# A change to a kernel

A Trainium2 kernel in Tile. Each change is traced through the code before it is run; then its result is given, and at the end why.

## The inputs

From the reference program:

~~~python
D_MODEL = 1024
BATCH = 1
SEQ = 1024
DEPTH = 1
SSD_EXPAND = 2
SSD_D_INNER = SSD_EXPAND * D_MODEL
SSD_HEAD_DIM = 64
SSD_N_HEADS = SSD_D_INNER // SSD_HEAD_DIM
SSD_N_GROUPS = 4
SSD_HEADS_PER_GROUP = SSD_N_HEADS // SSD_N_GROUPS
SSD_D_STATE = 128
SSD_CONV_WIDTH = 4
SSD_CHUNK = 128
SSD_CONV_DIM = SSD_D_INNER + 2 * SSD_N_GROUPS * SSD_D_STATE
DT_MIN = 1e-3
DT_MAX = 1e-1
SC_WIDTH = D_MODEL
SC_CONV_WIDTH = 3
N_BRANCHES = 2
D_FF = 2816
FFN_CONV_WIDTH = 3
EPS = 1e-6
IN_SPLIT_SIZES = (SSD_D_INNER, SSD_CONV_DIM, SSD_N_HEADS,
                  SC_WIDTH, SC_WIDTH, SC_WIDTH, N_BRANCHES * D_MODEL)
D_IN_PROJ = sum(IN_SPLIT_SIZES)
kernel_name = "hybrid_ssd_shortconv_adaln_block"
_drawn_inputs = setup_inputs
def setup_inputs(seed: int = 0) -> dict:
    key = jax.random.key(seed)
    ks = jax.random.split(key, 32)
    f32 = jnp.float32
    def dense(k, fan_in, fan_out, scale=1.0):
        return jax.random.normal(k, (DEPTH, fan_in, fan_out), f32) * (scale * fan_in ** -0.5)
    def gain(k, n):
        return 1.0 + 0.05 * jax.random.normal(k, (DEPTH, n), f32)
    def small(k, shape, s=0.02):
        return s * jax.random.normal(k, shape, f32)
    u = jax.random.uniform(ks[8], (DEPTH, SSD_N_HEADS), f32)
    dt0 = jnp.exp(u * (np.log(DT_MAX) - np.log(DT_MIN)) + np.log(DT_MIN))
    dt_bias = dt0 + jnp.log(-jnp.expm1(-dt0))
    a_log = jnp.log(jax.random.uniform(ks[9], (DEPTH, SSD_N_HEADS), f32, 1.0, 16.0))
    return {
        "x": jax.random.normal(ks[0], (BATCH, SEQ, D_MODEL), f32),
        "c": jax.random.normal(ks[1], (BATCH, D_MODEL), f32),
        "ada_w": dense(ks[2], D_MODEL, 6 * D_MODEL, 0.5),
        "ada_b": small(ks[3], (DEPTH, 6 * D_MODEL)),
        "mix_pre_g": gain(ks[4], D_MODEL),
        "mix_post_g": gain(ks[5], D_MODEL),
        "w_in": dense(ks[6], D_MODEL, D_IN_PROJ),
        "ssd_conv_w": jax.random.normal(ks[7], (DEPTH, SSD_CONV_WIDTH, SSD_CONV_DIM), f32) * SSD_CONV_WIDTH ** -0.5,
        "ssd_conv_b": small(ks[10], (DEPTH, SSD_CONV_DIM)),
        "ssd_dt_bias": dt_bias,
        "ssd_a_log": a_log,
        "ssd_d": 1.0 + 0.1 * jax.random.normal(ks[11], (DEPTH, SSD_N_HEADS), f32),
        "ssd_norm_g": gain(ks[12], SSD_D_INNER),
        "w_ssd_out": dense(ks[13], SSD_D_INNER, D_MODEL),
        "sc_conv_w": jax.random.normal(ks[14], (DEPTH, SC_CONV_WIDTH, SC_WIDTH), f32) * SC_CONV_WIDTH ** -0.5,
        "w_sc_out": dense(ks[15], SC_WIDTH, D_MODEL),
        "w_o": dense(ks[16], D_MODEL, D_MODEL),
        "ffn_pre_g": gain(ks[17], D_MODEL),
        "ffn_post_g": gain(ks[18], D_MODEL),
        "w_up": dense(ks[19], D_MODEL, 2 * D_FF),
        "ffn_conv_w": jax.random.normal(ks[20], (DEPTH, FFN_CONV_WIDTH, 2 * D_FF), f32) * FFN_CONV_WIDTH ** -0.5,
        "ffn_conv_b": small(ks[21], (DEPTH, 2 * D_FF)),
        "w_down": dense(ks[22], D_FF, D_MODEL),
    }
def setup_inputs(seed=0):
    import zlib
    import numpy as np
    out = dict(_drawn_inputs(seed))
    spreads = {}
    factors = {'mix_post_g': 3.4,
     'ssd_conv_b': 8.0,
     'ssd_d': 4.643,
     'ssd_norm_g': 6.223,
     'ffn_pre_g': 2.99,
     'ffn_post_g': 3.975,
     'ffn_conv_b': 7.261}
    for name, (base, spread) in spreads.items():
        noise = np.random.default_rng([zlib.crc32(name.encode()), seed]).standard_normal(out[name].shape)
        drawn = base * np.exp(spread * noise) if base else spread * noise
        out[name] = __import__('jax').numpy.asarray(drawn.astype(out[name].dtype))
    for name, factor in factors.items():
        out[name] = (out[name] * factor).astype(out[name].dtype)
    return out
~~~

## The kernel

This version passes the check below. Parts that the changes do not touch are left out, as marked.

~~~python
from contextlib import ExitStack
import concourse.bass as bass
import concourse.tile as tile
from concourse import mybir
from concourse.masks import make_identity
from concourse._compat import with_exitstack
F32 = mybir.dt.float32
F32R = mybir.dt.float32r
BF16 = mybir.dt.bfloat16
AF = mybir.ActivationFunctionType
ALU = mybir.AluOpType
P = 128
T = 1024
D = 1024
KT = D // P
NG = 4
# ... lines 17 to 25 left out
]
@with_exitstack
def hybrid_kernel(ctx: ExitStack, tc: tile.TileContext, x, pack, ada_w, w_in,
                  w_ssd, w_sc, w_o, w_up, w_down, out):
    nc = tc.nc
    V, S, G, PE, SY = nc.vector, nc.scalar, nc.gpsimd, nc.tensor, nc.sync
    const = ctx.enter_context(tc.tile_pool(name="const", bufs=1))
    rawp = ctx.enter_context(tc.tile_pool(name="rawp", bufs=4))
    ev = ctx.enter_context(tc.tile_pool(name="ev", bufs=4))
    qp = ctx.enter_context(tc.tile_pool(name="qp", bufs=10))
    act = ctx.enter_context(tc.tile_pool(name="act", bufs=36))
    small = ctx.enter_context(tc.tile_pool(name="small", bufs=4))
    dram = ctx.enter_context(tc.tile_pool(name="dram", bufs=1, space=bass.MemoryType.DRAM))
    class Scope:
        def __init__(self):
            self.es = ExitStack()
        def pool(self, name, bufs, **kw):
            return self.es.enter_context(tc.tile_pool(name=name, bufs=bufs, **kw))
        def psum(self, name, bufs):
            return self.pool(name, bufs, space=bass.MemoryType.PSUM)
        def close(self):
            self.es.close()
    cur = {}
    def evt(name):
        return ev.tile([P, T], F32, tag="ev", name=name)
    def qt(name):
        return qp.tile([P, 512], F32, tag="q", name=name)
    def bank(name):
        return cur["sp"].tile([P, 512], F32, tag="sp", name=name)
    npack = sum(n for _, n in PACK)
    pk = const.tile([P, npack], F32, name="pk")
    SY.dma_start(pk, pack)
    cv = {}
    off = 0
    for nm, n in PACK:
        cv[nm] = pk[:, off:off + n]
        off += n
    ident = const.tile([P, P], F32, name="ident")
    make_identity(nc, ident)
    ones = const.tile([P, P], F32, name="ones")
    G.memset(ones, 1.0)
    nhalf = const.tile([P, 1], F32, name="nhalf")
    G.memset(nhalf, -0.5)
    xbc_d = [dram.tile([P, 6, T], F32, name=f"xbc_d{g}") for g in range(NG)]
    z_d = [dram.tile([P, 4, T], F32, name=f"z_d{g}") for g in range(NG)]
    y_d = [dram.tile([P, 4, T], F32, name=f"y_d{g}") for g in range(NG)]
    ysc_d = [dram.tile([P, T], F32, name=f"ysc_d{i}") for i in range(KT)]
    gate_d = [dram.tile([P, T], F32, name=f"gate_d{i}") for i in range(16)]
# ... lines 74 to 79 stand in the diff
        m = small.tile([P, 1], F32, tag="ms", name=name + "_m")
        V.tensor_scalar(m, ss, 1.0 / n, EPS, op0=ALU.mult, op1=ALU.add)
        r = small.tile([P, 1], F32, tag="rstd", name=name)
        G.tensor_tensor(r, m, nhalf, op=ALU.pow)
        return r
    def load_raw(src, name):
        raw = rawp.tile([P, T], F32, tag="raw", name=name + "_raw")
        SY.dma_start(raw, src)
        return raw
    def split(src, hi, lo):
        S.copy(hi, src)
        V.tensor_sub(lo, src, hi.bitcast(F32))
    def load_split(src, name):
        raw = load_raw(src, name)
        hi = cur["wp"].tile([P, T], F32R, tag="hi", name=name + "_hi")
        lo = cur["wp"].tile([P, T], F32R, tag="lo", name=name + "_lo")
        split(raw, hi, lo)
        return [(hi[:, k * P:(k + 1) * P], lo[:, k * P:(k + 1) * P]) for k in range(8)]
    def small_split(src, name):
        hi = cur["ws"].tile([P, 512], F32R, tag="whi", name=name + "_hi")
        lo = cur["ws"].tile([P, 512], F32R, tag="wlo", name=name + "_lo")
        split(src, hi, lo)
        return [(hi[:, k * P:(k + 1) * P], lo[:, k * P:(k + 1) * P]) for k in range(4)]
    def gemm_into(ps, A, W):
        n = len(A)
        for k in range(n):
            wh, wl = W[k]
            for th in range(2):
                ah, al = A[k][th]
                PE.matmul(ps[th], wh, ah, start=(k == 0), stop=False)
                PE.matmul(ps[th], wh, al, start=False, stop=False)
            for th in range(2):
                PE.matmul(ps[th], wl, A[k][th][0], start=False, stop=(k == n - 1))
    def gemm(A, W, name):
        ps = cur["pm"].tile([P, 2, 512], F32, tag="mm", name=name)
        gemm_into([ps[:, 0, :], ps[:, 1, :]], A, W)
        return ps.rearrange("p a b -> p (a b)")
    def product(ps, A, W, first):
        for k in range(4):
            wh, wl = W[k]
            ah, al = A[k]
            skip = not first
            PE.matmul(ps, wh, ah, start=(first and k == 0), stop=False, skip_group_check=skip)
            PE.matmul(ps, wh, al, start=False, stop=False, skip_group_check=skip)
            PE.matmul(ps, wl, ah, start=False, stop=(k == 3), skip_group_check=skip)
    def pair(A, src0, src1, name):
        r0 = load_raw(src0, name + "_0")
        r1 = load_raw(src1, name + "_1")
        b11, b21, b12, b22 = r0[:, 0:512], r0[:, 512:T], r1[:, 0:512], r1[:, 512:T]
        w11 = small_split(b11, name + "_b11")
        w21 = small_split(b21, name + "_b21")
        def tt(n):
            return cur["ws"].tile([P, 512], F32, tag="t", name=f"{name}_{n}", bufs=3)
        t1 = tt("t1")
        V.tensor_sub(t1, b12, b11)
        w1 = small_split(t1, name + "_t1")
        t2 = tt("t2")
        V.tensor_sub(t2, b22, t1)
        w2 = small_split(t2, name + "_t2")
        w22 = small_split(b22, name + "_b22")
        t3 = tt("t3")
        V.tensor_sub(t3, b22, b12)
        w3 = small_split(t3, name + "_t3")
        t4 = tt("t4")
        V.tensor_sub(t4, b21, t2)
        w4 = small_split(t4, name + "_t4")
        p1 = bank(name + "_p1")
        p2 = bank(name + "_p2")
        p5 = bank(name + "_p5")
        u0 = evt(name + "_u0")
        u1 = evt(name + "_u1")
        product(p1, A["11"], w11, True)
        q1 = qt(name + "_q1")
        S.copy(q1, p1)
        product(p2, A["12"], w21, True)
        V.tensor_tensor(u0[:, 0:512], p2, q1, op=ALU.add)
        product(p5, A["s1"], w1, True)
        q5 = qt(name + "_q5")
        S.copy(q5, p5)
        product(p1, A["s2"], w2, False)
        q6 = qt(name + "_q6")
        S.copy(q6, p1)
        product(p5, A["s4"], w22, False)
        V.tensor_tensor(u1[:, 0:512], p5, q6, op=ALU.add)
        product(p1, A["s3"], w3, False)
        V.tensor_tensor(u1[:, 512:T], p1, q5, op=ALU.add)
        product(p1, A["22"], w4, False)
        S.copy(u0[:, 512:T], p1)
        return u0, u1
    def new_act(name, pool=None):
        if pool is None:
            return act.tile([P, 512], F32R, tag="act", name=name)
        return pool.tile([P, 512], F32R, tag="sx", name=name)
    def split_act(src, name, pool=None):
        d = (new_act(name + "h", pool), new_act(name + "l", pool))
        split(src, *d)
        return d
    csil = const.tile([P, 8], F32, name="csil")
    S.activation(csil, cv["c"], AF.Silu)
    def ada_chan(i, name):
        acc = evt(name)
        for k in range(KT):
            pc = load_raw(ada_w[k * P:(k + 1) * P, i * D:(i + 1) * D], f"{name}_p{k}")
            if k == 0:
                V.tensor_scalar(acc, pc, csil[:, 0:1], None, op0=ALU.mult)
            else:
                V.scalar_tensor_tensor(acc, pc, csil[:, k:k + 1], acc, op0=ALU.mult, op1=ALU.add)
        ps = bank(name + "_ps")
        for j in range(KT):
            PE.matmul(ps[:, j:j + 1], acc[:, j * P:(j + 1) * P], ones[:, 0:1], start=True, stop=True)
        r = const.tile([P, 8], F32, name=name + "_c")
        V.tensor_add(r, ps[:, 0:8], cv["ada_b"][:, i * 8:(i + 1) * 8])
        return r
    def plus_one(r, g):
        V.scalar_tensor_tensor(r, r, 1.0, cv[g], op0=ALU.add, op1=ALU.mult)
        return r
    def ada_gate(i, g, dst, name):
        r = ada_chan(i, name)
        V.tensor_mul(r, r, cv[g])
        for hf in range(2):
            d = qt(f"{name}_d{hf}")
            for j in range(4):
                V.tensor_scalar(d[:, j * P:(j + 1) * P], ident, r[:, hf * 4 + j:hf * 4 + j + 1], None, op0=ALU.mult)
            ps = bank(f"{name}_ps{hf}")
            PE.matmul(ps, ones, d, start=True, stop=True)
            e = qt(f"{name}_e{hf}")
            S.copy(e, ps)
            SY.dma_start(dst[:, hf * 512:hf * 512 + 512], e)
    junk = const.tile([P, D], BF16, name="junk")
    def sumsq(src, name):
# ... lines 210 to 246 stand in the diff
        ph = Scope()
        cur["sx"] = ph.pool("sx", 20)
        cur["ws"] = ph.pool("ws", 7)
        cur["sp"] = ph.psum("b8", 8)
        return ph
    ph = pair_scope()
    tokS = const.tile([P, NCH, 4, 32], F32, name="tokS")
    def load_x(th):
        xs = []
        for j in range(4):
            i = th * 4 + j
            xt = evt(f"x{i}")
            SY.dma_start(xt, x[i * P:(i + 1) * P, :])
            r = rstd_from(sumsq(xt, f"xss{i}"), D, f"xr{i}")
            V.tensor_scalar(xt, xt, r, None, op0=ALU.mult)
# ... lines 262 to 296 stand in the diff
            u = qt(f"dt_u{th}")
            V.tensor_scalar(u, e, 1.0, None, op0=ALU.add)
            l = qt(f"dt_l{th}")
            S.activation(l, u, AF.Ln)
            V.tensor_scalar(v, v, 0.0, None, op0=ALU.max)
            V.tensor_add(v, v, l)
            V.scalar_tensor_tensor(e, u, -1.0, e, op0=ALU.add, op1=ALU.subtract)
            V.reciprocal(u, u)
            V.tensor_mul(e, e, u)
            V.tensor_sub(v, v, e)
            a = qt(f"dt_a{th}")
            V.tensor_scalar(a, v, nega, None, op0=ALU.mult)
            cs = qt(f"dt_cs{th}")
            for c in range(4):
                sl = slice(c * P, (c + 1) * P)
                V.tensor_tensor_scan(cs[:, sl], ones, a[:, sl], 0.0, op0=ALU.mult, op1=ALU.add)
            SY.dma_start(acs_d[th * 4:th * 4 + 4].rearrange("c h l -> h c l"),
                         cs[0:32, :].rearrange("h (c l) -> h c l", c=4))
            st = qt(f"dt_st{th}")
            S.copy(st[0:32, :], cs[0:32, :])
            V.tensor_copy(st[32:64, :], v[32:64, :])
            S.activation(st[64:96, :], cs[64:96, :], AF.Exp)
            for c in range(4):
                sl = slice(c * P, (c + 1) * P)
                S.activation(st[96:128, sl], cs[96:128, sl], AF.Exp, scale=-1.0,
                             bias=cs[96:128, c * P + P - 1:c * P + P])
            ps = bank(f"tokps{th}")
# ... lines 324 to 330 stand in the diff
            u = us[o]
            t = g * 6 + j + o
            w = cv["ssd_w"][:, t * 4:t * 4 + 4]
            v = evt(f"xv{t}")
            S.activation(v, u, AF.Identity, scale=w[:, 3:4], bias=cv["ssd_b"][:, t:t + 1])
            for k in (2, 1, 0):
                s = 3 - k
                V.scalar_tensor_tensor(v[:, s:], u[:, :T - s], w[:, k:k + 1], v[:, s:], op0=ALU.mult, op1=ALU.add)
            S.activation(v, v, AF.Silu)
            SY.dma_start(xbc_d[g][:, j + o, :], v)
    def z_pair(g, j):
        us = pair(A1, w_in[1 + g * 10 + 6 + j], w_in[1 + g * 10 + 7 + j], f"z{g}_{j}")
        for o in range(2):
            S.activation(us[o], us[o], AF.Silu)
            SY.dma_start(z_d[g][:, j + o, :], us[o])
# ... lines 346 to 358 stand in the diff
        a21[k] = split_act(t, f"a21b_{k}")
    A1p = [(A1["11"][k], a21[k]) for k in range(4)] + [(A1["12"][k], A1["22"][k]) for k in range(4)]
    ph = Scope()
    ld = ph.pool("ld", 2)
    sw = ph.pool("sw", 1)
    mask = sw.tile([P, P], F32, name="mask")
    G.memset(mask, 1.0)
    G.affine_select(out=mask, in_=mask, pattern=[[1, P]], base=0, channel_multiplier=-1,
# ... lines 367 to 372 stand in the diff
        for c in range(NCH):
            nm = f"{g}_{c}"
            if c % 2 == 0:
                tsl = slice(c * P, c * P + 256)
                xb = ld.tile([P, 6, 256], F32, tag="xb", name=f"xb{nm}")
                SY.dma_start(xb, xbc_d[g][:, :, tsl])
                zt = ld.tile([P, 4, 256], F32, tag="zt", name=f"zt{nm}")
                SY.dma_start(zt, z_d[g][:, :, tsl])
                yo = ld.tile([P, 4, 256], F32, tag="yo", name=f"yo{nm}")
            cs = slice((c % 2) * P, (c % 2) * P + P)
            hs = slice(g * 8, g * 8 + 8)
            E = ld.tile([P, 8, P], F32, tag="E", name=f"E{nm}")
            SY.dma_start(E.rearrange("p h l -> p (h l)"),
                         acs_d[c, hs, :].rearrange("h l -> (h l)").partition_broadcast(P))
            if c < NCH - 1 and c > 0:
                cd = small.tile([P, 8], F32, tag="cd", name=f"cd{nm}")
                S.activation(cd, E[:, :, P - 1], AF.Exp)
            tS = tokS[:, c]
            ps = bank(f"xT{nm}")
            for i in range(4):
                PE.transpose(ps[:, i * P:(i + 1) * P], xb[:, i, cs], ident)
            xdt = sw.tile([P, 8, 64], F32, tag="xdt", name=f"xdt{nm}", bufs=2)
            V.tensor_tensor(xdt, ps.rearrange("p (h d) -> p h d", h=8), bc(tS[:, 1, hs], 64), op=ALU.mult)
            pb = bank(f"BT{nm}")
            PE.matmul(pb[:, P:2 * P], xb[:, 4, cs], xb[:, 5, cs], start=True, stop=True)
            sm = sw.tile([P, P], F32, tag="sm", name=f"sm{nm}")
            V.tensor_tensor(sm, pb[:, P:2 * P], mask, op=ALU.mult)
            if c < NCH - 1:
                PE.transpose(pb[:, 0:P], xb[:, 4, cs], ident)
                Bt = sw.tile([P, P], F32, tag="Bt", name=f"Bt{nm}")
                S.copy(Bt, pb[:, 0:P])
                xw = sw.tile([P, 8, 64], F32, tag="xw", name=f"xw{nm}")
                G.tensor_tensor(xw, xdt, bc(tS[:, 3, hs], 64), op=ALU.mult)
            for h in range(8):
                V.tensor_scalar(E[:, h, :], E[:, h, :], tS[:, 0, g * 8 + h:g * 8 + h + 1], 0.0,
                                op0=ALU.subtract, op1=ALU.min)
            S.activation(E, E, AF.Exp)
            V.tensor_tensor(E, E, sm.unsqueeze(1).to_broadcast([P, 8, P]), op=ALU.mult)
            pd = bank(f"yd{nm}")
            for h in range(8):
                PE.matmul(pd[:, h * 64:(h + 1) * 64], E[:, h, :], xdt[:, h, :], start=True, stop=True)
            y = sw.tile([P, 512], F32, tag="y", name=f"y{nm}", bufs=2)
            if c > 0:
                po = bank(f"yoff{nm}")
                PE.matmul(po, xb[:, 5, cs], state, start=True, stop=True)
                V.tensor_tensor(y.rearrange("p (h d) -> p h d", h=8), po.rearrange("p (h d) -> p h d", h=8),
                                bc(tS[:, 2, hs], 64), op=ALU.mult)
                V.tensor_tensor(y, pd, y, op=ALU.add)
            else:
                S.copy(y, pd)
            if c < NCH - 1:
                pst = bank(f"st{nm}")
                PE.matmul(pst, Bt, xw.rearrange("p h d -> p (h d)"), start=True, stop=True)
                ns = sw.tile([P, 512], F32, tag="state", name=f"state{nm}", bufs=2)
                if c > 0:
                    G.tensor_tensor(ns.rearrange("p (h d) -> p h d", h=8),
                                    state.rearrange("p (h d) -> p h d", h=8), bc(cd, 64), op=ALU.mult)
                    V.tensor_tensor(ns, pst, ns, op=ALU.add)
                else:
                    S.copy(ns, pst)
# ... lines 433 to 457 stand in the diff
        ct = evt(f"sct{i}")
        S.copy(ct, pc)
        W = load_split(w_in[41 + i * 3 + 1], f"wsh{i}")
        ph = gemm(A1p, W, f"sch{i}")
        V.tensor_tensor(ct, ph, ct, op=ALU.mult)
        w = cv["sc_w"][:, i * 3:i * 3 + 3]
        u = evt(f"scu{i}")
        S.activation(u, ct, AF.Copy, scale=w[:, 2:3])
        for k in (1, 0):
            s = 2 - k
            V.scalar_tensor_tensor(u[:, s:], ct[:, :T - s], w[:, k:k + 1], u[:, s:], op0=ALU.mult, op1=ALU.add)
        W = load_split(w_in[41 + i * 3 + 2], f"wsb{i}")
        pb = gemm(A1p, W, f"scb{i}")
        V.tensor_tensor(u, pb, u, op=ALU.mult)
        SY.dma_start(ysc_d[i], u)
    def gate_tile(i):
# ... lines 474 to 581 stand in the diff
        for j in range(2):
            t = j * KF + i
            w = cv["ffn_w"][:, t * 3:t * 3 + 3]
            v = evt(f"uv{i}_{j}")
            S.activation(v, us[j], AF.Identity, scale=w[:, 2:3], bias=cv["ffn_b"][:, t:t + 1])
            for k in (1, 0):
                s = 2 - k
                V.scalar_tensor_tensor(v[:, s:], us[j][:, :T - s], w[:, k:k + 1], v[:, s:], op0=ALU.mult, op1=ALU.add)
            if j == 0:
                S.activation(v, v, AF.Silu)
            vs.append(v)
        V.tensor_mul(vs[0], vs[0], vs[1])
        SY.dma_start(f_d[i], vs[0])
    ph.close()
    ph = Scope()
    wd = ph.pool("wd", 5)
    fa = ph.pool("fa", 14)
    gp = ph.pool("gp", 1)
    cur["sp"] = ph.psum("b8", 8)
    G2 = gp.tile([P, D], F32, name="G2")
    SY.dma_start(G2, g_d[1])
    LAST = 5
    def down_mm(pss, op, j, k):
        fh, fl, wh, wl = op
        js = slice(j * P, (j + 1) * P)
        for oh in range(2):
            os = slice(oh * 512, oh * 512 + 512)
            PE.matmul(pss[j][oh], fh[:, js], wh[:, os], start=(k == 0), stop=False)
            PE.matmul(pss[j][oh], fh[:, js], wl[:, os], start=False, stop=False)
        for oh in range(2):
            os = slice(oh * 512, oh * 512 + 512)
            PE.matmul(pss[j][oh], fl[:, js], wh[:, os], start=False, stop=(k == KF - 1))
    for th in range(2):
        pss = [[bank(f"dps{th}_{j}_{oh}") for oh in range(2)] for j in range(4)]
        ops = []
        for k in range(KF):
            raw = qt(f"fr{th}_{k}")
            SY.dma_start(raw, f_d[k][:, th * 512:th * 512 + 512])
            fh = new_act(f"fh{th}_{k}")
            if k % 2:
                fl = fa.tile([P, 512], F32R, tag="fa", name=f"fl{th}_{k}")
            else:
                fl = new_act(f"fl{th}_{k}")
            split(raw, fh, fl)
            wr = load_raw(w_down[k * P:(k + 1) * P, :], f"wd{th}_{k}")
            wh = wd.tile([P, T], F32R, tag="hi", name=f"wd_hi{th}_{k}")
            wl = wd.tile([P, T], F32R, tag="lo", name=f"wd_lo{th}_{k}")
# ... lines 629 to 633 left out
        for j in range(4):
# ... lines 635 to 637 left out
            xt = load_raw(x1_d[i], f"x1r{i}")
# ... lines 639 to 646 left out
def _layout(a):
# ... lines 648 to 663 left out
    def tiles(m, cs):
# ... lines 665 to 668 left out
    ws = g("w_ssd_out")[0]
    oc = [i * P for i in range(8)]
    w_ssd = np.concatenate([tiles(ws[:1024], oc), tiles(ws[1024:], oc)])
    w_sc = tiles(g("w_sc_out")[0], oc)
# ... lines 673 to 682 left out
    parts = {
# ... lines 684 to 696 left out
        "dt_bias": np.tile(g("ssd_dt_bias")[0], 4)[:, None],
# ... lines 698 to 705 left out
def kernel(**inputs):
# ... lines 707 to 710 left out
    for name, a in zip(_NAMES, _layout(inputs)):
        arrays[f"in_{name}_dram"] = a
        args.append(nc.dram_tensor(f"in_{name}_dram", a.shape, mybir.dt.from_np(a.dtype), kind="ExternalInput").ap())
    args.append(nc.dram_tensor("out_0_dram", (1, T, D), F32, kind="ExternalOutput").ap())
# ... lines 715 to 718 left out
~~~

## The check

Each version is built for the chip and then run in the instruction-level simulator with its race detector on. The run must end, and the outputs must be finite and agree with the reference within bounds. A version can fail by a data race, a semaphore race, a deadlock, NaN or inf, wrong values, a read of memory that it has not written, or a refusal by the build. The simulator fills memory that was never written with NaN and refuses most reads of bytes that still belong to an earlier tile. Tile gives a tile its slot at its first write; tiles of one tag take their slots in the order in which the code first writes them, while other ready work may be reordered; a deadlock over slots is found when the kernel is built.

## Change 1, to the kernel above

~~~diff
--- before.py
+++ after.py
@@ -74,6 +74,7 @@
     f_d = [dram.tile([P, T], F32, name=f"f_d{i}") for i in range(KF)]
     x1_d = [dram.tile([P, D], F32, name=f"x1_d{i}") for i in range(NCH)]
     g_d = [dram.tile([P, D], F32, name=f"g_d{i}") for i in range(2)]
+    h2_d = [dram.tile([P, 512], F32, name=f"h2_d{k}") for k in range(KT)]
     a21_d = [dram.tile([P, 512], F32, name=f"a21_d{k}") for k in range(4)]
     acs_d = dram.tile([NCH, 32, P], F32, name="acs_d")
     def rstd_from(ss, n, name):
@@ -210,37 +211,44 @@
         ss = small.tile([P, 1], F32, tag="ss", name=name)
         S.activation(junk, src, AF.Square, accum_out=ss)
         return ss
-    def channels(tiles, th, s, b, name, keep, A, plain=None):
+    def channels(tiles, th, s, b, name):
         for k in range(KT):
             ps = bank(f"{name}_t{th}_{k}")
             for j in range(4):
                 PE.transpose(ps[:, j * P:(j + 1) * P], tiles[j][:, k * P:(k + 1) * P], ident)
             t = qt(f"{name}_a{th}_{k}")
-            V.tensor_scalar(t, ps, s[:, k:k + 1], b[:, k:k + 1], op0=ALU.mult, op1=ALU.add)
-            kk = k % 4
-            if th == 1 and k < 4:
-                keep["21"].append(t)
+            S.activation(t, ps, AF.Identity, scale=s[:, k:k + 1], bias=b[:, k:k + 1])
+            yield t
+    def build_lower(ts, A, name, plain=None):
+        keep = {"21": [], "s1": []}
+        for k, t in enumerate(ts):
+            if k < 4:
+                u = cur["sx"].tile([P, 512], F32, tag="sx", name=f"{name}_k21_{k}")
+                G.tensor_copy(u, t)
+                keep["21"].append(u)
                 if plain is not None:
                     SY.dma_start(a21_d[k], t)
                     plain.append(split_act(t, f"{name}21_{k}", cur["sx"]))
-            elif th == 1:
+            else:
                 A["22"].append(split_act(t, f"{name}22_{k}"))
-                s1t = qt(f"{name}_s1_{k}")
-                V.tensor_add(s1t, t, keep["21"][kk])
-                keep["s1"].append(s1t)
-                A["s1"].append(split_act(s1t, f"{name}s1_{k}"))
-            elif k < 4:
+                u = cur["sx"].tile([P, 512], F32, tag="sx", name=f"{name}_ks1_{k}")
+                G.tensor_tensor(u, t, keep["21"][k - 4], op=ALU.add)
+                keep["s1"].append(u)
+                A["s1"].append(split_act(u, f"{name}s1_{k}"))
+        return keep
+    def build_upper(ts, A, keep, name):
+        for k, t in enumerate(ts):
+            if k < 4:
                 A["11"].append(split_act(t, f"{name}11_{k}"))
-                s2t, s3t = keep["s1"][kk], keep["21"][kk]
-                V.tensor_sub(s2t, s2t, t)
+                s2t, s3t = keep["s1"][k], keep["21"][k]
+                G.tensor_tensor(s2t, s2t, t, op=ALU.subtract)
                 A["s2"].append(split_act(s2t, f"{name}s2_{k}", None if k < 2 else cur["sx"]))
-                V.tensor_sub(s3t, t, s3t)
+                G.tensor_tensor(s3t, t, s3t, op=ALU.subtract)
                 A["s3"].append(split_act(s3t, f"{name}s3_{k}", cur["sx"]))
             else:
                 A["12"].append(split_act(t, f"{name}12_{k}"))
-                s4t = keep["s1"][kk]
-                V.tensor_sub(s4t, t, s4t)
-                A["s4"].append(split_act(s4t, f"{name}s4_{k}", cur["sx"]))
+                G.tensor_tensor(t, t, keep["s1"][k - 4], op=ALU.subtract)
+                A["s4"].append(split_act(t, f"{name}s4_{k}", cur["sx"]))
     def operands():
         return {n: [] for n in ("11", "12", "22", "s1", "s2", "s3", "s4")}
     def pair_scope():
@@ -262,35 +270,26 @@
             xs.append(xt)
         return xs
     xs = load_x(1)
-    mod = bank("mod01")
-    for k in range(KT):
-        for i in range(2):
-            pc = rawp.tile([P, T], F32, tag="raw", name=f"ada{i}_{k}")
-            SY.dma_start(pc, ada_w[k * P:(k + 1) * P, i * D:(i + 1) * D])
-            for j in range(KT):
-                PE.matmul(mod[:, i * 8 + j:i * 8 + j + 1], pc[:, j * P:(j + 1) * P], csil[:, k:k + 1],
-                          start=(k + i + j == 0), stop=(k == KT - 1 and i == 1 and j == KT - 1))
-    modc = const.tile([P, 16], F32, name="modc")
-    V.tensor_add(modc, mod[:, 0:16], cv["ada_b"][:, 0:16])
-    sh1 = modc[:, 0:8]
-    s1 = plus_one(modc[:, 8:16], "mix_pre_g")
+    s1 = plus_one(ada_chan(1, "sc1"), "mix_pre_g")
+    sh1 = ada_chan(0, "sh1")
     A1 = operands()
-    keep = {"21": [], "s1": []}
     a21 = []
-    channels(xs, 1, s1, sh1, "h", keep, A1, a21)
-    channels(load_x(0), 0, s1, sh1, "h", keep, A1)
-    def dt_phase():
+    keep = build_lower(channels(xs, 1, s1, sh1, "h"), A1, "h", a21)
+    build_upper(channels(load_x(0), 0, s1, sh1, "h"), A1, keep, "h")
+    def dt_gemm():
         raw = load_raw(w_in[0], "wdt")
         W = small_split(raw[:, 0:512], "wdt0") + small_split(raw[:, 512:T], "wdt1")
         pss = [bank("dtps0"), bank("dtps1")]
         Ap = [(A1["11"][k], a21[k]) for k in range(4)] + [(A1["12"][k], A1["22"][k]) for k in range(4)]
         gemm_into(pss, Ap, W)
+        for th in range(2):
+            S.activation(dtv[:, th * 512:th * 512 + 512], pss[th], AF.Identity, bias=cv["dt_bias"])
+    def dt_phase():
         nega = const.tile([P, 1], F32, name="nega")
         S.activation(nega, cv["a_log"], AF.Exp)
         V.tensor_scalar(nega, nega, -1.0, None, op0=ALU.mult)
         for th in range(2):
-            v = qt(f"dt_v{th}")
-            V.tensor_scalar(v, pss[th], cv["dt_bias"], None, op0=ALU.add)
+            v = dtv[:, th * 512:th * 512 + 512]
             e = qt(f"dt_e{th}")
             V.scalar_tensor_tensor(e, v, -1.0, v, op0=ALU.mult, op1=ALU.min)
             S.activation(e, e, AF.Exp)
@@ -324,7 +323,8 @@
             for j in range(4):
                 PE.transpose(ps[:, j * P:(j + 1) * P], st[:, j * P:(j + 1) * P], ident)
             V.tensor_copy(tokS[:, th * 4:th * 4 + 4], ps.rearrange("p (c q h) -> p c q h", c=4, q=4))
-    dt_phase()
+    dtv = evt("dtv")
+    dt_gemm()
     def xbc_pair(g, j):
         us = pair(A1, w_in[1 + g * 10 + j], w_in[1 + g * 10 + j + 1], f"x{g}_{j}")
         for o in range(2):
@@ -346,13 +346,16 @@
     for g in range(NG):
         for j in range(0, 6, 2):
             xbc_pair(g, j)
+        if g == 0:
+            dt_phase()
         for j in range(0, 4, 2):
             z_pair(g, j)
     ph.close()
     wps = Scope()
     cur["wp"] = wps.pool("wp", 2)
-    cur["pm"] = wps.psum("pm", 2)
-    cur["sp"] = wps.psum("sp", 4)
+    pss = Scope()
+    cur["pm"] = pss.psum("pm", 2)
+    cur["sp"] = pss.psum("sp", 4)
     for k in range(4):
         t = qt(f"a21r{k}")
         SY.dma_start(t, a21_d[k])
@@ -367,6 +370,15 @@
                     compare_op=ALU.is_ge, fill=0.0)
     def bc(ap, n):
         return ap.unsqueeze(2).to_broadcast([P, ap.shape[1], n])
+    pend = []
+    def ssd_late():
+        pn, y2, r, nm, yo, g, c = pend.pop(0)
+        rs = sw.tile([P, P], F32, tag="rs", name=f"rs{nm}", bufs=2)
+        V.tensor_scalar(rs, ident, r, None, op0=ALU.mult)
+        tc.keep_in_program_order(PE.matmul(pn[:, 0:P], ones, rs, start=True, stop=True))
+        V.tensor_tensor(y2, y2, pn[:, 0:P].unsqueeze(1).to_broadcast([P, 4, P]), op=ALU.mult)
+        if c % 2 == 1:
+            SY.dma_start(y_d[g][:, :, (c - 1) * P:(c + 1) * P], yo)
     def ssd_group(g):
         state = None
         xb = zt = yo = None
@@ -433,25 +445,23 @@
                 state = ns
             pt = bank(f"yT{nm}")
             for i in range(4):
-                PE.transpose(pt[:, i * P:(i + 1) * P], y[:, i * P:(i + 1) * P], ident)
+                ins = PE.transpose(pt[:, i * P:(i + 1) * P], y[:, i * P:(i + 1) * P], ident)
+            tc.keep_in_program_order(ins)
+            if pend:
+                ssd_late()
             y2 = yo[:, :, cs]
             for i in range(4):
                 V.scalar_tensor_tensor(yo[:, i, cs], xb[:, i, cs], cv["ssd_d"][:, g * 4 + i:g * 4 + i + 1],
                                        pt[:, i * P:(i + 1) * P], op0=ALU.mult, op1=ALU.add)
-            G.tensor_tensor(y2, y2, zt[:, :, cs], op=ALU.mult)
+            V.tensor_tensor(y2, y2, zt[:, :, cs], op=ALU.mult)
             sq = sw.tile([P, 4, P], F32, tag="sq", name=f"sq{nm}", bufs=2)
             S.activation(sq, y2, AF.Square)
-            G.tensor_tensor(sq[:, 0:2, :], sq[:, 0:2, :], sq[:, 2:4, :], op=ALU.add)
-            G.tensor_tensor(sq[:, 0, :], sq[:, 0, :], sq[:, 1, :], op=ALU.add)
+            V.tensor_tensor(sq[:, 0:2, :], sq[:, 0:2, :], sq[:, 2:4, :], op=ALU.add)
+            V.tensor_tensor(sq[:, 0, :], sq[:, 0, :], sq[:, 1, :], op=ALU.add)
             pn = bank(f"nrm{nm}")
             PE.matmul(pn[:, P:P + 1], sq[:, 0, :], ones[:, 0:1], start=True, stop=True)
             r = rstd_from(pn[:, P:P + 1], 512, f"yr{nm}")
-            rs = sw.tile([P, P], F32, tag="rs", name=f"rs{nm}", bufs=2)
-            V.tensor_scalar(rs, ident, r, None, op0=ALU.mult)
-            PE.matmul(pn[:, 0:P], ones, rs, start=True, stop=True)
-            V.tensor_tensor(y2, y2, pn[:, 0:P].unsqueeze(1).to_broadcast([P, 4, P]), op=ALU.mult)
-            if c % 2 == 1:
-                SY.dma_start(y_d[g][:, :, (c - 1) * P:(c + 1) * P], yo)
+            pend.append((pn, y2, r, nm, yo, g, c))
     def sc_tile(i):
         W = load_split(w_in[41 + i * 3], f"wsc{i}")
         pc = gemm(A1p, W, f"scc{i}")
@@ -474,108 +484,135 @@
         W = load_split(w_in[65 + i], f"wg{i}")
         ps = gemm(A1p, W, f"gps{i}")
         u = evt(f"gu{i}")
-        S.activation(u, ps, AF.Sigmoid)
+        S.activation(u, ps, AF.Tanh, scale=0.5)
         SY.dma_start(gate_d[i], u)
     jobs = [(sc_tile, i) for i in range(8)] + [(gate_tile, i) for i in range(16)]
     cuts = [0, 4, 8, 12, 24]
     for g in range(NG):
         ssd_group(g)
+        if g == NG - 1:
+            ssd_late()
         for fn, i in jobs[cuts[g]:cuts[g + 1]]:
             fn(i)
-    ada_gate(2, "mix_post_g", g_d[0], "gt1")
-    s2 = plus_one(ada_chan(4, "sc2"), "ffn_pre_g")
-    sh2 = ada_chan(3, "sh2")
-    ada_gate(5, "ffn_post_g", g_d[1], "gt2")
+        if g == 0:
+            ada_gate(2, "mix_post_g", g_d[0], "gt1")
+        elif g == 1:
+            s2 = plus_one(ada_chan(4, "sc2"), "ffn_pre_g")
+        elif g == 2:
+            sh2 = ada_chan(3, "sh2")
+            ada_gate(5, "ffn_post_g", g_d[1], "gt2")
     ph.close()
+    cur["pm"] = cur["sp"] = None
+    pss.close()
+    pss = Scope()
+    cur["pm"] = pss.psum("pm3", 3)
+    cur["sp"] = pss.psum("sp2", 2)
     ph = Scope()
-    b4 = ph.pool("b4", 13)
+    b2 = ph.pool("b2", 27)
     gp = ph.pool("gp", 1)
     G1 = gp.tile([P, D], F32, name="G1")
     SY.dma_start(G1, g_d[0])
-    def reload_split(src, g, name):
+    def slot(pool, name):
+        if pool is act:
+            return act.tile([P, 512], F32R, tag="act", name=name)
+        return pool.tile([P, 512], F32R, tag="b2", name=name)
+    def reload_split(src, g, pool, name):
+        t = qt(name + "_r")
+        SY.dma_start(t, src)
+        d = (slot(pool, name + "h"), slot(pool, name + "l"))
+        if g is None:
+            split(t, *d)
+        else:
+            S.activation(d[0], t, AF.Copy, scale=g)
+            V.scalar_tensor_tensor(d[1], t, g, d[0].bitcast(F32), op0=ALU.mult, op1=ALU.subtract)
+        return d
+    def mm3(ps, A, W, k, n):
+        (ah, al), (wh, wl) = A, W
+        PE.matmul(ps, wh, ah, start=(k == 0), stop=False)
+        PE.matmul(ps, wh, al, start=False, stop=False)
+        PE.matmul(ps, wl, ah, start=False, stop=(k == n - 1))
+    def branches(th):
+        tsl = slice(th * 512, th * 512 + 512)
+        Ay = [reload_split(y_d[k // 4][:, k % 4, tsl], cv["norm_g"][:, k:k + 1], b2 if k < 13 else act, f"y{th}_{k}")
+              for k in range(16)]
+        As = [reload_split(ysc_d[k][:, tsl], None, act, f"ys{th}_{k}") for k in range(KT)]
+        mix = []
+        for i in range(KT):
+            gts = []
+            for o in range(2):
+                gt = qt(f"gt{th}_{i}_{o}")
+                SY.dma_start(gt, gate_d[2 * i + o][:, tsl])
+                gts.append(gt)
+            ps = cur["pm"].tile([P, 2, 512], F32, tag="mm", name=f"bps{th}_{i}")
+            for h in range(2):
+                W = load_split(w_ssd[h * 8 + i], f"wy{th}_{i}_{h}")
+                for k in range(8):
+                    mm3(ps[:, 0, :], Ay[h * 8 + k], W[k], h * 8 + k, 16)
+            W = load_split(w_sc[i], f"ws{th}_{i}")
+            for k in range(8):
+                mm3(ps[:, 1, :], As[k], W[k], k, 8)
+            for o in range(2):
+                V.scalar_tensor_tensor(gts[o], gts[o], 1.0, ps[:, o, :], op0=ALU.add, op1=ALU.mult)
+            V.tensor_add(gts[0], gts[0], gts[1])
+            pool = act if i < 7 else b2
+            d = (slot(pool, f"mix{th}_{i}h"), slot(pool, f"mix{th}_{i}l"))
+            S.activation(d[0], gts[0], AF.Copy, scale=0.5)
+            V.scalar_tensor_tensor(d[1], gts[0], 0.5, d[0].bitcast(F32), op0=ALU.mult, op1=ALU.subtract)
+            mix.append(d)
+        return mix
+    def out_pair(th, jp, mix):
+        xts, pss_ = [], []
+        for j in (2 * jp, 2 * jp + 1):
+            i = th * 4 + j
+            pss_.append(cur["pm"].tile([P, 2, 512], F32, tag="mm", name=f"ops{i}"))
+        for k in range(KT):
+            raw = load_raw(w_o[k * P:(k + 1) * P, :], f"wo{th}_{jp}_{k}")
+            wh = cur["wp"].tile([P, T], F32R, tag="hi", name=f"woh{th}_{jp}_{k}")
+            wl = cur["wp"].tile([P, T], F32R, tag="lo", name=f"wol{th}_{jp}_{k}")
+            split(raw, wh, wl)
+            mh, ml = mix[k]
+            for q in range(2):
+                js = slice((2 * jp + q) * P, (2 * jp + q + 1) * P)
+                ps = pss_[q]
+                for oh in range(2):
+                    os = slice(oh * 512, oh * 512 + 512)
+                    PE.matmul(ps[:, oh, :], mh[:, js], wh[:, os], start=(k == 0), stop=False)
+                    PE.matmul(ps[:, oh, :], mh[:, js], wl[:, os], start=False, stop=False)
+                for oh in range(2):
+                    os = slice(oh * 512, oh * 512 + 512)
+                    PE.matmul(ps[:, oh, :], ml[:, js], wh[:, os], start=False, stop=(k == KT - 1))
         res = []
-        t = evt(name + "_raw")
-        SY.dma_start(t, src)
-        for th in range(2):
-            sl = slice(th * 512, th * 512 + 512)
-            d = (new_act(f"{name}h{th}"), new_act(f"{name}l{th}"))
-            if g is None:
-                S.copy(d[0], t[:, sl])
-                V.tensor_sub(d[1], t[:, sl], d[0].bitcast(F32))
-            else:
-                S.activation(d[0], t[:, sl], AF.Copy, scale=g)
-                V.scalar_tensor_tensor(d[1], t[:, sl], g, d[0].bitcast(F32), op0=ALU.mult, op1=ALU.subtract)
-            res.append(d)
+        for q in range(2):
+            i = th * 4 + 2 * jp + q
+            xt = load_raw(x[i * P:(i + 1) * P, :], f"xr{i}")
+            pf = pss_[q].rearrange("p a b -> p (a b)")
+            r = rstd_from(sumsq(pf, f"oss{i}"), D, f"or{i}")
+            t = evt(f"ot{i}")
+            V.scalar_tensor_tensor(t, pf, r, G1, op0=ALU.mult, op1=ALU.mult)
+            V.tensor_add(t, t, xt)
+            SY.dma_start(x1_d[i], t)
+            r2 = rstd_from(sumsq(t, f"o2s{i}"), D, f"o2r{i}")
+            V.tensor_scalar(t, t, r2, None, op0=ALU.mult)
+            res.append(t)
         return res
-    acc = [None] * 8
-    mix = []
-    for part in range(3):
-        if part == 0:
-            A = [reload_split(ysc_d[k], None, f"ysc{k}") for k in range(KT)]
-        else:
-            A = [reload_split(y_d[(part - 1) * 2 + k // 4][:, k % 4, :],
-                              cv["norm_g"][:, (part - 1) * 8 + k:(part - 1) * 8 + k + 1], f"y{part}_{k}")
-                 for k in range(KT)]
-        for i in range(8):
-            W = load_split(w_sc[i] if part == 0 else w_ssd[(part - 1) * 8 + i], f"wb{part}_{i}")
-            gt = evt(f"gt{part}_{i}")
-            SY.dma_start(gt, gate_d[2 * i + (1 if part == 0 else 0)])
-            ps = gemm(A, W, f"bps{part}_{i}")
-            if part == 0:
-                acc[i] = b4.tile([P, T], F32, tag="b4", name=f"acc{i}")
-                V.tensor_tensor(acc[i], ps, gt, op=ALU.mult)
-            else:
-                V.tensor_tensor(gt, ps, gt, op=ALU.mult)
-                V.tensor_tensor(acc[i], acc[i], gt, op=ALU.add)
-            if part == 2:
-                m = []
-                for th in range(2):
-                    sl = slice(th * 512, th * 512 + 512)
-                    d = (new_act(f"mixh{i}_{th}"), new_act(f"mixl{i}_{th}"))
-                    S.copy(d[0], acc[i][:, sl])
-                    V.tensor_sub(d[1], acc[i][:, sl], d[0].bitcast(F32))
-                    m.append(d)
-                mix.append(m)
-    wo = []
-    for k in range(KT):
-        raw = load_raw(w_o[k * P:(k + 1) * P, :], f"wo{k}")
-        hi = b4.tile([P, T], F32R, tag="b4", name=f"wo_hi{k}")
-        if k < 5:
-            lo = b4.tile([P, T], F32R, tag="b4", name=f"wo_lo{k}")
-        else:
-            lo = cur["wp"].tile([P, T], F32R, tag="hi" if k == 5 else "lo", name=f"wo_lo{k}")
-        split(raw, hi, lo)
-        wo.append((hi, lo))
-    def out_tile(i, th, j):
-        js = slice(j * P, (j + 1) * P)
-        xt = load_raw(x[i * P:(i + 1) * P, :], f"xr{i}")
-        ps = cur["pm"].tile([P, 2, 512], F32, tag="mm", name=f"ops{i}")
-        for k in range(KT):
-            mh, ml = mix[k][th]
-            for oh in range(2):
-                os = slice(oh * 512, oh * 512 + 512)
-                PE.matmul(ps[:, oh, :], mh[:, js], wo[k][0][:, os], start=(k == 0), stop=False)
-                PE.matmul(ps[:, oh, :], mh[:, js], wo[k][1][:, os], start=False, stop=False)
-            for oh in range(2):
-                os = slice(oh * 512, oh * 512 + 512)
-                PE.matmul(ps[:, oh, :], ml[:, js], wo[k][0][:, os], start=False, stop=(k == KT - 1))
-        pf = ps.rearrange("p a b -> p (a b)")
-        r = rstd_from(sumsq(pf, f"oss{i}"), D, f"or{i}")
-        t = evt(f"ot{i}")
-        V.scalar_tensor_tensor(t, pf, r, G1, op0=ALU.mult, op1=ALU.mult)
-        V.tensor_add(t, t, xt)
-        SY.dma_start(x1_d[i], t)
-        r2 = rstd_from(sumsq(t, f"o2s{i}"), D, f"o2r{i}")
-        V.tensor_scalar(t, t, r2, None, op0=ALU.mult)
-        return t
-    A2 = operands()
-    keep = {"21": [], "s1": []}
-    channels([out_tile(4 + j, 1, j) for j in range(4)], 1, s2, sh2, "f", keep, A2)
-    xn = [out_tile(j, 0, j) for j in range(4)]
+    m1 = branches(1)
+    xn = out_pair(1, 0, m1) + out_pair(1, 1, m1)
+    for k, t in enumerate(channels(xn, 1, s2, sh2, "f")):
+        SY.dma_start(h2_d[k], t)
+    m0 = branches(0)
+    xn = out_pair(0, 0, m0) + out_pair(0, 1, m0)
     ph.close()
+    pss.close()
     wps.close()
     ph = pair_scope()
-    channels(xn, 0, s2, sh2, "f", keep, A2)
+    A2 = operands()
+    def lower():
+        for k in range(KT):
+            t = qt(f"h2r{k}")
+            SY.dma_start(t, h2_d[k])
+            yield t
+    keep = build_lower(lower(), A2, "f")
+    build_upper(channels(xn, 0, s2, sh2, "f"), A2, keep, "f")
     for i in range(KF):
         us = pair(A2, w_up[2 * i], w_up[2 * i + 1], f"u{i}")
         vs = []
~~~

### Trace

Step 1. The diff in order.
- `h2_d`: eight new DRAM tiles [128,512].
- `channels` becomes a generator. It evacuates each bank with `S.activation(..., scale=s, bias=b)` into tag "q". `build_lower` and `build_upper` form the operands; the kept copies move to tag "sx", and their arithmetic moves to GpSimd.
- Prologue: the `mod` bank, fed from "raw" tiles, is replaced by `ada_chan(1, "sc1")` and `ada_chan(0, "sh1")`, which use tags "ev" and "sp". The tile `modc` goes.
- `dt_phase` is split into `dt_gemm`, which fills `dtv` (tag "ev"), and a later `dt_phase` after the three x pairs of group 0.
- PSUM pools "pm" and "sp" get their own scope `pss`, later replaced by "pm3" (3) and "sp2" (2).
- SSD: the tail of each chunk is deferred through `pend`; some GpSimd operations move to VectorE.
- Gates become tanh. The ada jobs move between groups.
- The branch phase is rewritten per token half, with pool "b2" (27).
- The FFN input reloads `h2_d`.

Step 2. Values in the new `channels` and builders. The activation gives `s*ps + b`, the same affine form as the removed `tensor_scalar`. In `build_upper`, `s2t = s1 - t11`, `s3t = t11 - t21`, and at k = 4..7 `t = t12 - keep["s1"][k-4]`. That list entry already holds s2, as the removed in-place code also had it. The reads of `keep` name tiles written in `build_lower`. All GpSimd operands (`u`, `t`, `keep`) are SBUF tiles, so the Trainium skill's rule that GpSimd cannot touch PSUM is kept.

Step 3. Tag "act" for A1: "22" takes 8, s1 8, "11" 8, s2 for k < 2 takes 4, "12" 8. The sum is 36 against `bufs=36`, an exact fit.

Step 4. Tag "sx", 20 slots. `build_lower` takes three per k for k = 0..3 (12), then four `ks1` (16). `build_upper` adds s3_0 (18) and s3_1 (20). s2_2 then takes the slots of `k21_0` and `k21_1`, which are free after the s3_0 and s3_1 splits. s3_2 needs two more, and only the eight `a21` slots can supply them, after `dt_gemm`. Does `dt_gemm` depend on s3_2? It reads "11", `a21`, "12" and "22", with W from "ws". The "12" tiles lie in "act" and come from `t` of k = 4..7 in "q" (10 slots); `t` of k = 2 and 3 is released by in-place GpSimd writes that need no new slot. `dt_gemm` can run ahead, so no cycle arises in this tag.

Step 5. The prologue, tag "ev". `ev` has `bufs=4`. `xs = load_x(1)` runs j = 0..3, and each trip does `xt = evt(f"x{i}")` with i = 4, 5, 6, 7. All four slots are filled with x4..x7. The tiles stay in use, because `channels(xs, 1, ...)` reads them later in `PE.transpose(..., tiles[j][:, k * P:(k + 1) * P], ident)` for k = 0..7. The last reader of x4 is the transpose at k = 7.

The next "ev" tile is the fifth: `ada_chan(1, "sc1")` does `acc = evt(name)` and first writes it with `V.tensor_scalar(acc, pc, csil[:, 0:1], ...)`. It therefore needs one of x4..x7 released. Can that happen before `s1` exists?

Step 6. Releasing x4 takes eight transposes, one per `bank(f"{name}_t{th}_{k}")`. Under `pair_scope`, `cur["sp"]` is "b8" with 8 banks, which is the whole PSUM of the core, and nothing else occupies it here. Two orders are possible.

In code order, the bank `sc1_ps` is the first "sp" tile written after this point, ahead of `h_t1_0`. Its first write is `PE.matmul(ps[:, j:j + 1], acc[...], ...)`, which needs `acc`. By the rule of the check, `h_t1_0` is first written after `sc1_ps`. So no transpose of x4 can be issued before `acc` exists, and `acc` waits for x4.

Step 7. Would looser ordering over banks break the cycle? Suppose the transposes went first. k = 0 to 7 take banks 1 to 8. Each bank is released only after `S.activation(t, ps, AF.Identity, scale=s[:, k:k + 1], bias=b[:, k:k + 1])`, where `s` is `s1` and `b` is `sh1`. `s1` comes from `V.tensor_add(r, ps[:, 0:8], ...)` on `sc1_ps`, which needs a ninth bank. x4 is released only once all eight are written, so all eight are held when `acc` finally gets a slot. The matmul into `sc1_ps` then has no bank. Even the loose order closes a cycle: `sc1_ps` → bank → evacuation → `s1` → `sc1_ps`.

Step 8. Could a slot of "ev" come from elsewhere? `load_x` is printed in full: four `evt` calls, no spare. Before it, no `evt` call is printed at kernel level. The removed code drew its ada pieces from `rawp` tiles of tag "raw" and accumulated in PSUM, so it needed no "ev" slot at this point. Those lines carried the property that is now gone. `sh1` would add a sixth "ev" tile, in the same position.

Step 9. Remaining places, briefly. `pend` holds `pn` across one chunk: the next chunk's xT, BT, yd, yoff, st and yT rotate through the other three of four "sp" banks, and `ssd_late` runs before the new `pn`. No cycle shows. The final `ssd_late` after group 3 empties the list, so every `y_d` half is stored.

Gates: `(tanh(v/2) + 1) * ps`, summed and scaled by 0.5, equals the sigmoid gating.

`branches`, tag "act": Ay 13..15 take 6, As 16, mix 0..6 take 14, which is 36. Tag "b2": Ay 0..12 take 26, and mix 7 needs 2 against one free slot. The Ay slots are released after the i = 7 matmuls, which precede mix 7, so this fits.

PSUM: "pm3" is 3 × 2 banks and "sp2" is 2, eight in total. Scopes close as ph, pss, wps, the reverse of opening.

`tc.keep_in_program_order` is not defined in the printed lines; its acceptance is assumed.

Step 10. Weighing. The forecast is a slot deadlock found at build time: x4..x7 fill "ev", `acc` of "sc1" needs a fifth slot, and the only path that frees one runs through banks whose turn or release depends on `acc`. It holds on every schedule, under strict or loose bank order, and comes ahead of anything at run time. The only competing outcome is a refusal while the code is traced, such as an unknown builder call, and nothing printed supports that.

Verdict before the run: it deadlocks (chance of passing: 4 in 100).

### Result

The version deadlocked.

~~~text
DeadlockException: Deadlock detected!
Tile sc1_216 (needed by I-219, InstTensorScalarPtr from kernel.py::185) is waiting for a slot of tag 'ev' of pool 'ev' (bufs=4); all of that tag's slots are held by x4_180, x5_189, x6_198, x7_207.
Tile sc1_p4_raw_229 (needed by I-230, InstDMACopy from kernel.py::88) is waiting for a slot of tag 'raw' of pool 'rawp' (bufs=4); all of that tag's slots are held by sc1_p0_raw_217, sc1_p1_raw_220, sc1_p2_raw_223, sc1_p3_raw_226.
If the tiles on a line above must be live at the same time, raise bufs= for their tag or give some of them another tag.
  line 752, in kernel: with tile.TileContext(nc) as tc:
~~~

## Trying a fix

Steps 5 and 6 found it: `sc1_216` is the fifth "ev" tile, behind x4_180, x5_189, x6_198 and x7_207. The "raw" line, `sc1_p4_raw_229` behind four pieces, only follows. `ada_chan` must run before `load_x(1)`; a larger `bufs` would cost space.

~~~diff
--- before.py
+++ after.py
@@ -270,7 +270,7 @@
             xs.append(xt)
         return xs
-    xs = load_x(1)
     s1 = plus_one(ada_chan(1, "sc1"), "mix_pre_g")
     sh1 = ada_chan(0, "sh1")
+    xs = load_x(1)
     A1 = operands()
     a21 = []
~~~

Both accumulators now take "ev" slots while it is empty, and each is released by its eight matmuls before x6 and x7 need the slots. Space is unchanged. The main risk is tag "sx": s3_2 waits for the `a21` slots that `dt_gemm` frees, and s4 then ends at exactly 20 slots. `dt_gemm` needs none of the waiting tiles, so this should pass; a hidden fault in the rewritten branch phase remains possible. Chance of passing: 80 in 100.

The patched version passed the check.

The pass confirms that `ada_chan` ahead of `load_x(1)` cures the fault for the check; the patched version was not run on a chip. In it x6 and x7 wait for the accumulators' slots. That `ada_chan` "must" run first is too strict: the message itself also offers a larger `bufs` or another tag. The forecast's "s3_2 waits for the `a21` slots" is too strict: `ks1_0` and `ks1_1` can also come free, after the subtractions at k = 4 and 5.

## Why change 1 failed

The deciding rule is the check's own: a tile gets its slot at its first write, and tiles of one tag are first written in code order. A full tag therefore stops any later tile whose result the holders need before they can be released. Before the change, the prologue summed in PSUM from "raw" tiles, and `ada_chan` ran only after the SSD groups, when the x tiles were gone.

On a chip. The build stops while the instructions are being ordered, so no program exists and nothing reaches a chip.

The trace in hindsight. Step 5 decided it by counting the "ev" slots, and steps 6 and 7 closed the cycle under both bank orders; that the bank order is the blocking link is likely, since the message names only slots. One claim proves false, without touching the verdict: step 4 says that only the eight `a21` slots can serve s3_2. `ks1_0` and `ks1_1` are last read by the subtractions at k = 4 and 5, which need no new "sx" slot, so their slots can come free without `dt_gemm`. Recounted: 36 "act" tiles for A1, 6 + 16 + 14 = 36 "act" tiles in `branches`, and 3 × 2 + 2 = 8 banks hold. The trace did not foresee the "raw" line, which is only a consequence. Step 9 assumed that `tc.keep_in_program_order` is accepted; the patched version keeps those calls and passes, which settles that doubt, and the pass leaves no fault in the later phases that this check could see.

To carry over. When a helper that takes a slot of a rotating tag is moved or newly called at some place, count the tiles of that tag already live there. If they fill the tag, check whether freeing every one of them needs the helper's own result or a tile, of any tag, ordered behind one of the helper's.
